# A change to a kernel

A Trainium2 kernel in Tile for eight cores. Each change is traced through the code before it is run; then its result is given, and at the end why.

## The inputs

From the reference program:

~~~python
D_MODEL = 1024
BATCH = 1
SEQ = 1024
DEPTH = 1
DEC_BATCH = 1
DEC_SEQ = 256
PAST_LEN = 128
D_PLE = 256
D_CONV = D_MODEL // 2
D_RWKV = D_MODEL // 2
HEAD_SIZE = 64
N_HEADS = D_RWKV // HEAD_SIZE
LORA_W = 64
LORA_A = 64
LORA_G = 128
D_FF = 11 * D_MODEL // 4
NORM_EPS = 1e-6
GN_EPS = HEAD_SIZE * 1e-5
IN_SIZES = (D_CONV, D_CONV, D_CONV, D_RWKV, D_RWKV, D_RWKV,
            LORA_W + LORA_A, LORA_W + LORA_A, LORA_G, D_MODEL, D_MODEL)
IN_COLS = sum(IN_SIZES)
kernel_name = 'hybrid_bidir_conv_rwkv7_encoder'
_drawn_inputs = setup_float32
def setup_float32(seed: int = 0) -> dict:
    key = jax.random.key(0)
    ks = iter(jax.random.split(key, 48))
    L = DEPTH
    def nrm(shape, scale):
        return scale * jax.random.normal(next(ks), shape, jnp.float32)
    def gain(shape):
        return 1.0 + nrm(shape, 0.05)
    return {
        'x_prompt': nrm((BATCH, SEQ, D_MODEL), 1.0),
        'x_sample': nrm((DEC_BATCH, DEC_SEQ, D_MODEL), 1.0),
        'p_prompt': nrm((DEPTH, BATCH, SEQ, D_PLE), 1.0),
        'p_sample': nrm((DEPTH, DEC_BATCH, DEC_SEQ, D_PLE), 1.0),
        'norm_mix_pre': gain((L, D_MODEL)),
        'norm_mix_post': gain((L, D_MODEL)),
        'norm_ffn_pre': gain((L, D_MODEL)),
        'norm_ffn_post': gain((L, D_MODEL)),
        'norm_ple_post': gain((L, D_MODEL)),
        'w_in': nrm((L, D_MODEL, IN_COLS), D_MODEL ** -0.5),
        'conv_w': nrm((L, 3, D_CONV), 3 ** -0.5),
        'conv_b': nrm((L, D_CONV), 0.02),
        'w_branch_a': nrm((L, D_CONV, D_MODEL), D_CONV ** -0.5),
        'shift_mu': jax.random.uniform(next(ks), (L, 2, LORA_W + LORA_A), jnp.float32, 0.2, 0.8),
        'decay_w0': -3.0 + nrm((L, 2, D_RWKV), 1.5),
        'decay_w2': nrm((L, 2, LORA_W, D_RWKV), 0.1),
        'iclr_a0': nrm((L, 2, D_RWKV), 0.5),
        'iclr_a2': nrm((L, 2, LORA_A, D_RWKV), LORA_A ** -0.5),
        'gate_g2': nrm((L, LORA_G, D_RWKV), LORA_G ** -0.5),
        'k_k': 0.85 + nrm((L, D_RWKV), 0.05),
        'k_a': 1.0 + nrm((L, D_RWKV), 0.05),
        'r_k': nrm((L, N_HEADS, HEAD_SIZE), 0.1),
        'gn_w': gain((L, D_RWKV)),
        'gn_b': nrm((L, D_RWKV), 0.02),
        'w_branch_b': nrm((L, D_RWKV, D_MODEL), D_RWKV ** -0.5),
        'w_out': nrm((L, D_MODEL, D_MODEL), D_MODEL ** -0.5),
        'w_up': nrm((L, D_MODEL, 2 * D_FF), D_MODEL ** -0.5),
        'ffn_conv_w': nrm((L, 3, 2 * D_FF), 3 ** -0.5),
        'ffn_conv_b': nrm((L, 2 * D_FF), 0.02),
        'w_down': nrm((L, D_FF, D_MODEL), D_FF ** -0.5),
        'w_ple': nrm((L, D_PLE, D_MODEL), D_PLE ** -0.5),
        'w_ple_gate': nrm((L, D_MODEL, D_MODEL), D_MODEL ** -0.5),
    }
def setup_float32(seed=0):
    import zlib
    import numpy as np
    out = dict(_drawn_inputs(seed))
    spreads = {}
    factors = {'conv_b': 4.466,
     'decay_w2': 3.699,
     'k_k': 3.633,
     'k_a': 3.395,
     'gn_w': 3.322,
     'gn_b': 8.0,
     'ffn_conv_b': 3.845}
    for name, (base, spread) in spreads.items():
        noise = np.random.default_rng([zlib.crc32(name.encode()), seed]).standard_normal(out[name].shape)
        drawn = base * np.exp(spread * noise) if base else spread * noise
        out[name] = __import__('jax').numpy.asarray(drawn.astype(out[name].dtype))
    for name, factor in factors.items():
        out[name] = (out[name] * factor).astype(out[name].dtype)
    return out
def setup_inputs():
    return {k: jnp.asarray(v).astype(jnp.bfloat16) for k, v in setup_float32(0).items()}
~~~

## The kernel

This version passes the check below. Parts that the changes do not touch are left out, as marked.

~~~python
import contextlib
import math
import ml_dtypes
import numpy as np
import concourse.bass as bass
from concourse import mybir
from concourse.replica_groups import CoreAddress, get_dma_mask_from_physical, logical_to_physical_core_id
BF = mybir.dt.bfloat16
F32 = mybir.dt.float32
I32 = mybir.dt.int32
ACT = mybir.ActivationFunctionType
ALU = mybir.AluOpType
AX = mybir.AxisListType
P = 128
KO = 8
CDEC = math.exp(-0.5)
UW = 1288
NL = 166
LH = 168
NF = 164
def input_shard_spec():
    h8 = ("core_a", "core_b", "hbm")
# ... lines 23 to 42 left out
    def put(name, a):
        nonlocal off
        a = np.asarray(a, dtype=np.float32).reshape(128, -1)
        cols[name] = (off, off + a.shape[1])
        parts.append(a)
        off += a.shape[1]
# ... lines 49 to 71 left out
def _mask_table():
    m = np.ones((8, 40, 1), dtype=np.float32)
    m[0, 0:2] = 0
    m[7, 2:4] = 0
    m[0, 4:6] = 0
    m[7, 38:40] = 0
    return m.reshape(8 * 40, 1).astype(ml_dtypes.bfloat16)
def kernel(tc, ins, outs):
    nc = tc.nc
    V, S, G, T, SY = nc.vector, nc.scalar, nc.gpsimd, nc.tensor, nc.sync
# ... lines 82 to 84 left out
    CW = ctab.shape[1]
    pid_s = nc.sync.partition_id()
    RG = [list(range(8))]
    def preload(name):
        tc.keep_in_program_order(S.preload_act_table_set(name))
    def tt(eng, out, a, b, op):
        return eng.tensor_tensor(out, a, b, op)
    with (
        tc.sbuf_pool(name="pers", bufs=1) as pp,
        tc.sbuf_pool(name="wts", bufs=1) as wp,
        tc.psum_pool(name="ps", bufs=1) as psp,
        contextlib.ExitStack() as ctx,
    ):
        cyc = [0]
        def psw(shape, dt=F32):
            return psp.tile(shape, dt, name="psw", tag="w", bufs=5)
        def psd(shape, dt=F32):
            return psp.tile(shape, dt, name="psd", tag="d", bufs=3)
        def psx(shape, dt=F32):
            cyc[0] += 1
            return psw(shape, dt) if cyc[0] % 8 < 5 else psd(shape, dt)
        ct = pp.tile([P, CW], BF, name="ct")
        def cc(name):
            a, b = ccol[name]
            return ct[:, a:b]
        ident = cc("ident")
        u_own = pp.tile([P, KO, LH], BF, name="u_own")
        yb = pp.tile([P, 4, NL], BF, name="yb", tag="yb")
        tg = pp.tile([P, 16, NL], BF, name="tg")
        ma = pp.tile([P, KO, NL], BF, name="ma")
        xe = pp.tile([P, KO, LH], BF, name="xe")
        xo = xe[:, :, 1:167]
        pT = pp.tile([P, 2, NF], BF, name="pT")
        vec = pp.tile([P, 58], F32, name="vec")
        fcv = pp.tile([P, 4, 44], F32, name="fcv")
        send = pp.tile([P, 8, NL], BF, name="send")
        recv = pp.tile([P, 8, NL], BF, name="recv")
        bcon = pp.tile([P, 4], F32, name="bcon")
        V.memset(bcon[:, 0:1], 1e-6)
        V.memset(bcon[:, 1:2], -0.5)
        V.memset(bcon[:, 2:3], 64e-5)
        G.memset(send[:], 0.0)
        WB = 5
        wq = []
        def wblk(src3, parts=P, pool=None, tag="wblk", bufs=WB, after=None, eng=None):
            t = (pool or wp).tile([P, 4096], BF, name="wblk", tag=tag, bufs=bufs)
            a, b = src3.shape[1], src3.shape[2]
            if after is not None:
                G.tensor_copy(t[0:1, 0:1], after) if eng is G else S.copy(t[0:1, 0:1], after)
            v = t[0:parts, 0:a * b].rearrange("p (a b) -> p a b", a=a)
            nc.sync.dma_start(out=v, in_=src3)
            return v
        w_in = ins["w_in"][0]
        def win_cols(c0, n):
            return w_in[:, c0:c0 + n].rearrange("(ko ki) n -> ki ko n", ki=P)
        kp_cm = tc.sbuf_pool(name="wkv", bufs=1, side="left")
        kp = kp_cm.__enter__()
        ka_cm = tc.sbuf_pool(name="wkva", bufs=1, side="right")
        ka = ka_cm.__enter__()
        if True:
            uT = kp.tile([P, KO, 1280], BF, name="uT", tag="U20")
            xab = kp.tile([P, 2, 1024], BF, name="xab", tag="X0")
            xa, xb = xab[:, 0, :], xab[0:40, 1, :]
            mk = ka.tile([40, 1], BF, name="mk")
            xpd, xsd = ins["x_prompt"][0], ins["x_sample"][0]
            nc.sync.dma_start(out=xa, in_=xpd[bass.ds(pid_s * 128, 128), :])
            nc.scalar.dma_start(out=ct[:, 0:2 * P], in_=cdram[:, 0:2 * P])
            nc.sync.dma_start(out=xb[0:2, :], in_=xpd[bass.ds((pid_s * 128 + 1022) % 1024, 2), :])
            nc.sync.dma_start(out=xb[2:4, :], in_=xpd[bass.ds((pid_s * 128 + 128) % 1024, 2), :])
            nc.sync.dma_start(out=xb[4:6, :], in_=xsd[bass.ds((pid_s * 32 + 254) % 256, 2), :])
            nc.sync.dma_start(out=xb[6:38, :], in_=xsd[bass.ds(pid_s * 32, 32), :])
            nc.sync.dma_start(out=xb[38:40, :], in_=xsd[bass.ds((pid_s * 32 + 32) % 256, 2), :])
            nc.sync.dma_start(out=mk[:], in_=mdram[bass.ds(pid_s * 40, 40), :])
            v1 = ka.tile([64, P], BF, name="v1")
            nc.scalar.dma_start(out=v1[0:8, :], in_=ins["norm_mix_pre"][0].rearrange("(r c) -> r c", c=P))
            nc.scalar.dma_start(out=v1[56:58, :], in_=ins["shift_mu"][0])
            wA = kp.tile([P, KO, 576], BF, name="wA", tag="W10")
            nc.scalar.dma_start(out=wA[:, :, 192:576], in_=win_cols(3072, 384))
            preload("natural_log_exp_and_others")
            xs = kp.tile([P, 10, 1024], BF, name="xs", tag="B20")
            for i in range(10):
                src = ins["x_prompt"][0, 128 * i:128 * (i + 1), :] if i < 8 else ins["x_sample"][0, 128 * (i - 8):128 * (i - 7), :]
                nc.sync.dma_start(out=xs[:, i, :], in_=src)
                if i == 1:
                    for q in range(3):
                        nc.sync.dma_start(
                            out=wA[:, :, 64 * q:64 * q + 64],
                            in_=w_in[:, bass.ds(pid_s * 64 + (1536 + 512 * q), 64)].rearrange("(ko ki) n -> ki ko n", ki=P),
                        )
            nc.sync.dma_start(out=ct[:, 2 * P:], in_=cdram[:, 2 * P:])
            for nm, r0, n in (("norm_mix_post", 8, 8), ("norm_ffn_pre", 16, 8),
                              ("norm_ffn_post", 24, 8), ("norm_ple_post", 32, 8), ("conv_b", 52, 4)):
                nc.gpsimd.dma_start(out=v1[r0:r0 + n, :], in_=ins[nm][0].rearrange("(r c) -> r c", c=P))
            nc.gpsimd.dma_start(out=v1[40:52, :], in_=ins["conv_w"][0].rearrange("t (r c) -> (t r) c", c=P))
            hb = kp.tile([P, 5, 64], BF, name="hb")
            for q, nm in enumerate(("k_k", "k_a", "r_k", "gn_w", "gn_b")):
                src = ins[nm][0:1, 0, :] if nm == "r_k" else ins[nm][0:1, :]
                nc.sync.dma_start(out=hb[:, q, :], in_=src.to_broadcast([P, 64]))
            wl2 = ka.tile([P, 2, P], BF, name="wl2")
            brow = ka.tile([P, 2, 2, 64], BF, name="brow")
            V.memset(wl2[:], 0.0)
            V.memset(brow[:], 0.0)
            nc.sync.dma_start(out=wl2[0:64, :, 0:64], in_=ins["decay_w2"][0].rearrange("d k n -> k d n"))
            nc.sync.dma_start(out=wl2[64:128, :, 64:128], in_=ins["iclr_a2"][0].rearrange("d k n -> k d n"))
            nc.sync.dma_start(out=brow[0:1, :, 0, :], in_=ins["decay_w0"][0:1, :, :])
            nc.sync.dma_start(out=brow[0:1, :, 1, :], in_=ins["iclr_a0"][0:1, :, :])
            g2 = ka.tile([P, 64], BF, name="g2")
            nc.sync.dma_start(out=g2[:], in_=ins["gate_g2"][0])
            v2 = ka.tile([44, 4, P], BF, name="v2")
            nc.sync.dma_start(out=v2[:, 0:3, :], in_=ins["ffn_conv_w"][0].rearrange("t (r c) -> r t c", c=P))
            nc.sync.dma_start(out=v2[:, 3, :], in_=ins["ffn_conv_b"][0].rearrange("(r c) -> r c", c=P))
            wz = ka.tile([P, 512], BF, name="wz")
            V.memset(wz[:], 0.0)
            pz = psd([P, 512])
            for _ in range(24):
                T.matmul(pz[:], wz[:, 0:P], wz[:], start=True, stop=True)
            pv = psd([P, 64], BF)
            T.transpose(pv[:, 0:58], v1[0:58, :], ident[0:58, 0:58])
            V.tensor_copy(vec[:], pv[:, 0:58])
            with tc.high_priority():
                V.tensor_scalar(xb, xb, mk[:, 0:1], None, ALU.mult)
            xgs = kp.tile([P, 2, KO, LH], BF, name="xgs", tag="X1")
            xg, sqo = xgs[:, 0], xgs[:, 1]
            gpre = vec[:, 0:8].unsqueeze(2)
            pt = psd([P, KO, P], BF)
            pt2 = psd([P, KO, 40], BF)
            for ko in range(KO):
                V.tensor_scalar(wA[:, ko, 192:576], wA[:, ko, 192:576], vec[:, ko:ko + 1], None, ALU.mult)
            omu = kp.tile([P, 2], F32, name="omu")
            V.tensor_scalar(omu[:], vec[:, 56:58], -1.0, 1.0, ALU.mult, ALU.add)
            with tc.high_priority():
                for ko in range(KO):
                    T.transpose(pt[:, ko, :], xa[:, ko * P:(ko + 1) * P], ident)
                for ko in range(KO):
                    T.transpose(pt2[:, ko, :], xb[:, ko * P:(ko + 1) * P], ident[0:40, 0:40])
                S.copy(xe[:, :, 2:130], pt[:])
                S.copy(xe[:, :, 130:168], pt2[:, :, 2:40])
                V.tensor_copy(xe[:, :, 0:2], pt2[:, :, 0:2])
            ps = psd([P, LH])
            zps = psd([P, 3, LH])
            with tc.high_priority():
                for h in range(2):
                    hs_ = slice(4 * h, 4 * h + 4)
                    tt(V, sqo[:, hs_, :], xe[:, hs_, :], xe[:, hs_, :], ALU.mult)
                for d in range(3):
                    for ko in range(KO):
                        T.matmul(zps[:, d, :], wA[:, ko, 192 + 128 * d:320 + 128 * d], xe[:, ko, :], start=ko == 0, stop=ko == KO - 1)
                    if d == 1:
                        for ko in range(KO):
                            T.matmul(ps[:], cc("ones"), sqo[:, ko, :], start=ko == 0, stop=ko == KO - 1)
            rso = ka.tile([P, LH], F32, name="rso")
            zn = ka.tile([P, 3, LH], F32, name="zn", tag="th", bufs=2)
            zs = ka.tile([P, 3, NF], BF, name="zs")
            zq = ka.tile([P, 2, NF], F32, name="zq", tag="th", bufs=2)
            with tc.high_priority():
                S.activation(rso[:], ps[:], ACT.Ln, bias=bcon[:, 0:1], scale=1.0 / 1024)
                S.activation(rso[:], rso[:], ACT.Exp, scale=-0.5)
                tt(V, zn[:], zps[:], rso[:].unsqueeze(1).to_broadcast([P, 3, LH]), ALU.mult)
                for d in range(2):
                    sh = 1 if d == 0 else 3
                    S.activation(zq[:, d, :], zn[:, d, 2:166], ACT.Copy, scale=omu[:, d:d + 1])
                    V.scalar_tensor_tensor(zs[:, d, :], zn[:, d, sh:sh + NF], vec[:, 56 + d:57 + d], zq[:, d, :], ALU.mult, ALU.add)
                S.activation(zs[0:64, 0:2, :], zs[0:64, 0:2, :], ACT.Tanh)
                S.activation(zs[:, 2, :], zn[:, 2, 2:166], ACT.Tanh, scale=0.5)
                V.tensor_scalar(zs[:, 2, :], zs[:, 2, :], 0.5, 0.5, ALU.mult, ALU.add)
            zr = ka.tile([P, 8, 3, NF], BF, name="zr")
            with tc.collective(replica_groups=RG, shared_outs=[zr[:]], sems=1) as cx:
                (zsem,) = cx.sems
                inc = cx.remote_dma_broadcast_einops(zr[:].rearrange("p r a f -> p r (a f)"), zs[:].rearrange("p a f -> p (a f)"), remote_sem=zsem, repeat="R p f -> S p R f")
                cx.wait_inc(zsem, inc, acquire=[zr[:]])
            wAs = wA
            for ko in range(KO):
                V.tensor_scalar(wA[:, ko, 0:192], wA[:, ko, 0:192], vec[:, ko:ko + 1], None, ALU.mult)
            ss = kp.tile([P, 10], F32, name="ss")
            rs = kp.tile([P, 10], F32, name="rs")
            rkv = kp.tile([P, 10, 3, 64], BF, name="rkv")
            r_ = rkv[:, :, 0, :]
            k_ = rkv[:, :, 1, :]
            v_ = rkv[:, :, 2, :]
            sig = ka.tile([P, 10, 2, 2, 64], BF, name="sig")
            kkr = ka.tile([P, 10, 64], BF, name="kkr")
            kka = ka.tile([P, 10, 64], BF, name="kka")
            k1 = ka.tile([P, 10, 64], BF, name="k1")
            sq = ka.tile([P, 10, 64], F32, name="sq", tag="sq")
            bv = kp.tile([P, 10, 64], BF, name="bv")
            s10 = ka.tile([P, 10], F32, name="s10")
            rk10 = ka.tile([P, 10], F32, name="rk10")
            b10 = kp.tile([P, 10], F32, name="b10")
            nb = ka.tile([P, 10, 2, 64], BF, name="nb")
            kd = ka.tile([P, 10, 2, 64], BF, name="kd")
            nkk = ka.tile([P, 10, 64], BF, name="nkk")
            asig = sig[:, :, :, 1, :]
            eR = kp.tile([P, 4, 10, 2, 64], BF, name="eR", tag="Z")
            PQKR = ka.tile([P, 4, 10, 2, 64], BF, name="PQKR")
            Q2 = kp.tile([P, 10, 2, 64], BF, name="Q2")
            K2 = kp.tile([P, 10, 2, 64], BF, name="K2")
            X = [kp.tile([P, 2, 10, P], BF, name=f"X{q}", tag=f"X{q}") for q in range(2)]
            TT = kp.tile([P, 10, 4, P], BF, name="TT", tag="W10")
            GM = kp.tile([P, 2, 10, 4, P], BF, name="GM", tag="B20")
            def hbc(q, a, b):
                return hb[:, q, :].unsqueeze(1).to_broadcast([P, b - a, 64])
            def p_rkv(i2s):
                pss = []
                for i2 in i2s:
                    for i in (2 * i2, 2 * i2 + 1):
                        junk = ka.tile([P, 1024], BF, name="junk", tag="junk", bufs=1)
                        S.activation(junk[:], xs[:, i, :], ACT.Square, accum_out=ss[:, i:i + 1])
                        pt = psw([P, KO, P], BF)
                        for ko in range(KO):
                            T.transpose(pt[:, ko, :], xs[:, i, ko * P:(ko + 1) * P], ident)
                        V.tensor_copy(uT[:, :, 128 * i:128 * i + P], pt[:])
                    ps = psw([P, 2, 192])
                    for h in range(2):
                        c0 = 128 * (2 * i2 + h)
                        for ko in range(KO):
                            T.matmul(ps[:, h, :], uT[:, ko, c0:c0 + P], wA[:, ko, 0:192], start=ko == 0, stop=ko == KO - 1)
                    pss.append(ps)
                a, b = 2 * i2s[0], 2 * i2s[-1] + 2
                ms2 = ka.tile([P, b - a], F32, name="ms2", tag="ms2", bufs=2)
                V.tensor_scalar(ms2[:], ss[:, a:b], 1.0 / 1024, 1e-6, ALU.mult, ALU.add)
                tt(G, rs[:, a:b], ms2[:], bcon[:, 1:2].to_broadcast([P, b - a]), ALU.pow)
                for i in range(a, b):
                    ro, ri = rkv[:, i, :, :].rearrange("p q n -> p (q n)"), pss[(i - a) // 2][:, i % 2, :]
                    if i % 2:
                        V.tensor_scalar(ro, ri, rs[:, i:i + 1], None, ALU.mult)
                    else:
                        S.activation(ro, ri, ACT.Copy, scale=rs[:, i:i + 1])
            def zl(i, d):
                if i < 8:
                    return zr[:, i, d, 0:128]
                return zsm[:, d, 4 * (i - 8):4 * (i - 7), :].rearrange("p a b -> p (a b)")
            def p_lora(i2s):
                for i2 in i2s:
                    ps = psw([P, 2, 2, 128]) if i2 < 2 else psd([P, 2, 2, 128])
                    for h in range(2):
                        for d in range(2):
                            T.matmul(ps[:, h, d, :], zl(2 * i2 + h, d), wl2[:, d, :], start=True, stop=False)
                            T.matmul(ps[:, h, d, :], cc("ones"), brow[:, d, :, :].rearrange("p a b -> p (a b)"), start=False, stop=True)
                    th = ka.tile([P, 512], F32, name="th", tag="th", bufs=2)
                    S.activation(th[:], ps[:].rearrange("p a b c -> p (a b c)"), ACT.Tanh, scale=0.5)
                    V.tensor_scalar(sig[:, 2 * i2:2 * i2 + 2].rearrange("p i d a n -> p (i d a n)"),
                                    th[:], 0.5, 0.5, ALU.mult, ALU.add)
            def p_kk(a, b):
                n = b - a
                kr = kkr[:, a:b, :]
                tt(V, kr, k_[:, a:b], hbc(0, a, b), ALU.mult)
                tt(V, sq[:, a:b, :], kr, kr, ALU.mult)
                V.tensor_reduce(s10[:, a:b], sq[:, a:b, :], AX.X, ALU.add)
                V.tensor_scalar(s10[:, a:b], s10[:, a:b], 1e-24, None, ALU.max)
                tt(G, rk10[:, a:b], s10[:, a:b], bcon[:, 1:2].to_broadcast([P, n]), ALU.pow)
                tt(V, kr, kr, rk10[:, a:b].unsqueeze(2).to_broadcast([P, n, 64]), ALU.mult)
                V.tensor_scalar(nkk[:, a:b, :], kr, -1.0, None, ALU.mult)
                tt(V, kka[:, a:b, :], k_[:, a:b], hbc(1, a, b), ALU.mult)
                tt(V, k1[:, a:b, :], k_[:, a:b], kka[:, a:b, :], ALU.subtract)
            def p_dec(a, b):
                for i0 in range(a, b, 4):
                    n = min(4, b - i0)
                    for q, (nm, sc) in enumerate((("tri_i", -CDEC), ("tri_x", -CDEC), ("tri_s", -CDEC))):
                        ps = psw([P, 4, 2, 64])
                        for d in range(2):
                            T.matmul(ps[:, 0:n, d, :], cc(nm + str(d)), sig[:, i0:i0 + n, d, 0, :], start=True, stop=True)
                        dst = eR[:, q, i0:i0 + n].rearrange("p i d n -> p (i d n)")
                        srcp = ps[:, 0:n].rearrange("p i d n -> p (i d n)")
                        S.activation(dst, srcp, ACT.Exp, scale=sc)
                        if q == 0:
                            S.activation(eR[:, 3, i0:i0 + n].rearrange("p i d n -> p (i d n)"), srcp, ACT.Exp, scale=CDEC)
            def p_prod(a, b):
                for d in range(2):
                    tt(V, nb[:, a:b, d, :], nkk[:, a:b], asig[:, a:b, d, :], ALU.mult)
                    tt(V, PQKR[:, 0, a:b, d, :], nb[:, a:b, d, :], eR[:, 3, a:b, d, :], ALU.mult)
                    tt(V, kd[:, a:b, d, :], kka[:, a:b], asig[:, a:b, d, :], ALU.mult)
                    tt(V, kd[:, a:b, d, :], kd[:, a:b, d, :], k1[:, a:b], ALU.add)
                    tt(V, PQKR[:, 1, a:b, d, :], kd[:, a:b, d, :], eR[:, 3, a:b, d, :], ALU.mult)
                    tt(V, PQKR[:, 2, a:b, d, :], kkr[:, a:b], eR[:, 1, a:b, d, :], ALU.mult)
                    tt(V, PQKR[:, 3, a:b, d, :], r_[:, a:b], eR[:, 0, a:b, d, :], ALU.mult)
            def p_tt(a, b):
                for c2 in range(a // 2, b // 2):
                    pt = psw([P, 2, 4, P], BF)
                    for h in range(2):
                        for q in range(4):
                            T.transpose(pt[:, h, q, :], PQKR[:, q, 2 * c2 + h].rearrange("p d n -> p (d n)"), ident)
                    if c2 % 2:
                        S.copy(TT[:, 2 * c2:2 * c2 + 2], pt[:])
                    else:
                        V.tensor_copy(TT[:, 2 * c2:2 * c2 + 2], pt[:])
            def p_gram(c):
                for d in range(2):
                    sl = slice(64 * d, 64 * d + 64)
                    ps = psw([P, 4, P])
                    rhs = TT[sl, c, 2:4, :].rearrange("p q t -> p (q t)")
                    T.matmul(ps[:, 0:2, :].rearrange("p q t -> p (q t)"), TT[sl, c, 0, :], rhs, start=True, stop=True)
                    T.matmul(ps[:, 2:4, :].rearrange("p q t -> p (q t)"), TT[sl, c, 1, :], rhs, start=True, stop=True)
                    gmo, pso = GM[:, d, c].rearrange("p q t -> p (q t)"), ps[:].rearrange("p q t -> p (q t)")
                    if c >= 4 and d == 1:
                        S.copy(gmo, pso)
                        tt(V, gmo, gmo, cc("mask1"), ALU.mult)
                    elif c >= 4:
                        tt(V, gmo, pso, cc("mask0"), ALU.mult)
                    elif (c + d) % 2 == 0:
                        tt(V, gmo, pso, cc("mask" + str(d)), ALU.mult)
                    else:
                        S.copy(gmo, pso)
                        tt(G, gmo, gmo, cc("mask" + str(d)), ALU.mult)
            p_rkv((0,))
            p_rkv((1,))
            p_rkv((2,))
            p_kk(0, 4)
            p_rkv((3,))
            p_rkv((4,))
            zsm = ka.tile([P, 3, 8, 32], BF, name="zsm")
            for d in range(3):
                S.copy(zsm[:, d, :, :], zr[:, :, d, 132:164])
            p_lora((0, 1, 2, 3, 4))
            p_dec(0, 4)
            p_kk(4, 10)
# ... lines 400 to 404 left out
            p_gram(1)
            p_gram(2)
            p_gram(3)
            p_tt(4, 10)
            for h in range(2):
                hs_ = slice(4 * h, 4 * h + 4)
                tt(G, xg[:, hs_, :], xe[:, hs_, :], gpre[:, hs_, :].to_broadcast([P, 4, LH]), ALU.mult)
                tt(V, u_own[:, hs_, :], xg[:, hs_, :], rso[:].unsqueeze(1).to_broadcast([P, 4, LH]), ALU.mult)
            pv2 = psd([P, 4, 64], BF)
            for q in range(4):
                T.transpose(pv2[:, q, 0:44], v2[:, q, :], ident[0:44, 0:44])
            V.tensor_copy(fcv[:], pv2[:, :, 0:44])
            pa_ = ka.tile([P, 256], BF, name="pa_")
            pb_ = ka.tile([32, 256], BF, name="pb_")
            nc.sync.dma_start(out=pa_[:], in_=ins["p_prompt"][0, 0])
            nc.sync.dma_start(out=pb_[:], in_=ins["p_sample"][0, 0])
            G.memset(pT[:], 0.0)
            pt = psd([P, 2, 160], BF)
            for q in range(2):
                T.transpose(pt[:, q, 0:128], pa_[:, q * P:(q + 1) * P], ident)
                T.transpose(pt[:, q, 128:160], pb_[:, q * P:(q + 1) * P], ident[0:32, 0:32])
            V.tensor_copy(pT[:, :, 0:128], pt[:, :, 0:128])
            V.tensor_copy(pT[:, :, 132:164], pt[:, :, 128:160])
            wg = [wblk(win_cols(3456 + 512 * q, 512), after=rkv[0:1, 4, 0, 0:1]) for q in range(4)]
            wc = [wblk(win_cols(512 * q, 512), after=rkv[0:1, 4, 0, 0:1] if q == 0 else None) for q in range(3)]
            wa = []
            def f_conv(j):
                ps = psd([P, 3, LH])
                for q in range(3):
                    for ko in range(KO):
                        T.matmul(ps[:, q, :], wc[q][:, ko, 128 * j:128 * j + 128], u_own[:, ko, :], start=ko == 0, stop=ko == KO - 1)
                hs = kp.tile([P, LH], F32, name="hs", tag="hs", bufs=2)
                cv = kp.tile([P, LH], F32, name="cv", tag="cv", bufs=2)
                tm = kp.tile([P, NL], F32, name="tm", tag="tm", bufs=2)
                S.copy(hs[:], ps[:, 0, :])
                tt(V, cv[:], ps[:, 2, :], hs[:], ALU.mult)
                S.activation(tm[:], cv[:, 1:167], ACT.Identity, bias=vec[:, 52 + j:53 + j], scale=vec[:, 44 + j:45 + j])
                V.scalar_tensor_tensor(tm[:], cv[:, 0:166], vec[:, 40 + j:41 + j], tm[:], ALU.mult, ALU.add)
                V.scalar_tensor_tensor(tm[:], cv[:, 2:168], vec[:, 48 + j:49 + j], tm[:], ALU.mult, ALU.add)
                tt(V, yb[:, j, :], ps[:, 1, 1:167], tm[:], ALU.mult)
            def f_gate(o0):
                no = min(3, 16 - o0)
                ps = psd([P, 3, NL])
                for o in range(o0, o0 + no):
                    for ko in range(KO):
                        T.matmul(ps[:, o - o0, :], wg[o // 4][:, ko, 128 * (o % 4):128 * (o % 4) + 128], u_own[:, ko, 1:167], start=ko == 0, stop=ko == KO - 1)
                S.activation(tg[:, o0:o0 + no, :], ps[:, 0:no, :], ACT.Tanh, scale=0.5)
            def f_ba(o0):
                if not wa:
                    wa.append(wblk(ins["w_branch_a"][0].rearrange("(ko ki) n -> ki ko n", ki=P)))
                no = min(3, 8 - o0)
                ps = psd([P, 3, NL])
                for o in range(o0, o0 + no):
                    for ko in range(4):
                        T.matmul(ps[:, o - o0, :], wa[0][:, ko, 128 * o:128 * o + 128], yb[:, ko, :], start=ko == 0, stop=ko == 3)
                V.scalar_tensor_tensor(ma[:, o0:o0 + no, :], tg[:, o0:o0 + no, :], 1.0, ps[:, 0:no, :], ALU.add, ALU.mult)
# ... lines 461 to 468 left out
            gt = kp.tile([P, 10, 64], BF, name="gt")
            for a, b in ((0, 8), (8, 10)):
                ps = psw([P, 8, 64])
                for i in range(a, b):
                    T.matmul(ps[:, i - a, :], zl(i, 2), g2[:], start=True, stop=True)
                S.copy(gt[:, a:b, :], ps[:, 0:b - a, :])
            rk = ka.tile([P, 10, 64], BF, name="rk", tag="junk", bufs=1)
            rkf = ka.tile([P, 10, 64], F32, name="rkf", tag="sq")
# ... lines 477 to 479 left out
            V.tensor_reduce(b10[:], rkf[:], AX.X, ALU.add)
            tt(G, bv[:], v_, b10[:].unsqueeze(2).to_broadcast([P, 10, 64]), ALU.mult)
            tt(G, bv[:], bv[:], hbc(4, 0, 10), ALU.add)
            tt(G, bv[:], bv[:], gt[:], ALU.mult)
            tt(G, gt[:], gt[:], hbc(3, 0, 10), ALU.mult)
            wmd = kp.tile([P, 10, 2], F32, name="wmd")
            ps = psw([P, 10, 2])
            def step_of(c, d):
                if d == 0:
                    return c
                return 7 - c if c < 8 else 17 - c
            for d in range(2):
                for c in range(10):
                    T.matmul(ps[64 * d:64 * d + 64, step_of(c, d), :], sig[:, c, d, 0, :], cc("ind" + str(d)), start=True, stop=True)
            S.activation(wmd[:], ps[:], ACT.Exp, scale=-CDEC)
            AA = kp.tile([P, 4, 2, 10, P], BF, name="AA", tag="U20")
            Ab = [AA[:, q] for q in range(2)]
            ATb = [AA[:, 2 + q] for q in range(2)]
            cgs = ((0, 4), (4, 4), (8, 2))
            for c0, n in cgs:
                for d in range(2):
                    ps = psw([P, 4, P], BF)
                    for c in range(c0, c0 + n):
                        T.transpose(ps[:, c - c0, :], GM[:, d, c, 0, :], ident)
                    if d == 0:
                        S.copy(Ab[0][:, d, c0:c0 + n, :], ps[:, 0:n, :])
# ... lines 506 to 513 left out
            ka_cm.__exit__(None, None, None)
            wup = ctx.enter_context(tc.sbuf_pool(name="wup", bufs=1, side="right", reuse_waits="tile"))
            for j in range(7):
                Xi, Xo = X[j % 2], X[(j + 1) % 2]
                Ai, Ao = Ab[j % 2], Ab[(j + 1) % 2]
                ATo = ATb[j % 2]
                def AT(d, c):
                    return GM[:, d, c, 0, :] if j == 0 else ATb[(j + 1) % 2][:, d, c, :]
# ... lines 522 to 546 left out
            XF = X[1]
            for f in fills[:-3]:
                f()
            zpo = kp.tile([P, 5, 640], F32, name="zpo", tag="Z")
# ... lines 551 to 555 left out
            Sst = kp.tile([P, 10, 64], BF, name="Sst")
            Sall = kp.tile([P, 10, 64], BF, name="Sall")
            def put_s(j):
                S.copy(Sall[0:64, j, :], Sst[0:64, j, :])
                G.tensor_copy(Sall[64:128, 7 - j if j < 8 else 8, :], Sst[64:128, j, :])
            yo = kp.tile([P, 10, 64], BF, name="yo", tag="X0")
            st6 = kp.tile([P, 10, 6], F32, name="st6")
            mv = kp.tile([P, 10, 2], F32, name="mv")
            rv = kp.tile([P, 10, 1], F32, name="rv")
            m2 = kp.tile([P, 10, 1], F32, name="m2")
# ... lines 566 to 597 left out
            def p_re(c0, n):
                ps = psw([P, 4, P])
                T.matmul(ps[:, 0:n, :], ident, TT[:, c0:c0 + n, 3, :], start=True, stop=False)
                for d in range(2):
                    for c in range(c0, c0 + n):
                        T.matmul(ps[64 * d:64 * d + 64, c - c0, :], XF[:, d, c, 0:64], GM[:, d, c, 1, :], start=False, stop=c == c0 + n - 1)
                S.copy(Re[:, c0:c0 + n, :], ps[:, 0:n, :])
            groups = ((0, 1, 6, 7), (8, 9), (2, 3, 4, 5))
            pout = []
            def p_out1(cs):
                ps = psw([P, 4, 64])
                pout.append(ps)
                for i, c in enumerate(cs):
                    o = ps[:, i, :]
                    T.matmul(o, GM[:, 0, c, 3, :], v_[:, c, :], start=i == 0, stop=False)
                    T.matmul(o, GM[:, 1, c, 3, :], v_[:, c, :], start=False, stop=False)
                    T.matmul(o, GM[:, 0, c, 1, :], XF[:, 0, c, 64:128], start=False, stop=False)
                    T.matmul(o, GM[:, 1, c, 1, :], XF[:, 1, c, 64:128], start=False, stop=False)
# ... lines 616 to 628 left out
                def grp(ap):
                    if cs[0] == 0:
                        return ap[:, 0:8, :].rearrange("p (x y) o -> p x y o", y=2)[:, 0::3]
                    return ap[:, cs[0]:cs[-1] + 1, :]
# ... lines 633 to 674 left out
        for q in range(5):
            t = wup.tile([P, 2, KO, 256], BF, name="wu", tag="wu", bufs=5)
# ... lines 677 to 680 left out
        with tc.collective(replica_groups=RG, shared_outs=[recv[:]], sems=1) as cx:
            (rsem,) = cx.sems
            inc = cx.remote_dma_broadcast_einops(recv[:], send[:], remote_sem=rsem, rearrange="R p S f -> S p R f")
            cx.wait_inc(rsem, inc, acquire=[recv[:]], expected_ns=3000)
        with tc.sbuf_pool(name="post", bufs=1, side="left", reuse_waits="tile") as fp:
            mg = fp.tile([P, KO, NL], BF, name="mg")
            recv2 = fp.tile([P, 4, NL], BF, name="recv2")
# ... lines 688 to 690 left out
            for q in range(5, 11):
                if q < 9:
                    if q % 2:
                        t2 = fp.tile([P, 2, 2, KO, 256], BF, name="wu2", tag="big", bufs=2)
# ... lines 695 to 697 left out
                else:
                    t = wup.tile([P, 2, KO, 256], BF, name="wu", tag="wu", bufs=5)
# ... lines 700 to 703 left out
            for o0 in range(0, 8, 3):
# ... lines 705 to 710 left out
                tt(V, mg[:, o0:o0 + no, :], mg[:, o0:o0 + no, :], ma[:, o0:o0 + no, :], ALU.add)
            def expn(out, in_, scale=1.0 / 1024):
                S.activation(out, in_, ACT.Ln, bias=bcon[0:out.shape[0], 0:1], scale=scale)
                S.activation(out, out, ACT.Exp, scale=-0.5)
            x1 = fp.tile([P, KO, NL], F32, name="x1")
            mm = fp.tile([P, KO, NL], F32, name="mm")
            sqs = fp.tile([P, 3, KO, NL], BF, name="sqs")
            sxx = fp.tile([P, NL], F32, name="sxx")
            u2 = fp.tile([P, KO, NL], BF, name="u2")
# ... lines 720 to 742 left out
            rr = fp.tile([P, NL], F32, name="rr")
            rr2 = fp.tile([P, NL], F32, name="rr2")
            t2 = fp.tile([P, NL], F32, name="t2")
# ... lines 746 to 760 left out
            def kq(q):
                return {}
            hid = fp.tile([P, 22, NF], BF, name="hid")
# ... lines 764 to 768 left out
            for j in range(22):
# ... lines 770 to 774 left out
                for g in range(2):
                    cj = 22 * g + j
                    t = fp.tile([P, NF], F32, name=f"h{g}", tag=f"h{g}", bufs=3)
# ... lines 778 to 781 left out
                ge = fp.tile([P, NF], F32, name="ge", tag="ge", bufs=3)
# ... lines 783 to 785 left out
            ev = fp.tile([P, 8, 1024], BF, name="ev", tag="big", bufs=2)
            evs = fp.tile([P, 8, 256], BF, name="evs", tag="big", bufs=2)
            s32 = fp.tile([P, P], F32, name="s32")
# ... lines 789 to 791 left out
            gpl = fp.tile([P, 1280], BF, name="gpl")
# ... lines 793 to 813 left out
            x2b = fp.tile([P, KO, P], BF, name="x2b")
            x2s = fp.tile([P, 2, 4, 32], BF, name="x2s")
# ... lines 816 to 822 left out
            pw = fp.tile([P, 1280], BF, name="pw")
# ... lines 824 to 841 left out
            tq = fp.tile([P, 1280], BF, name="tq")
            tu = fp.tile([P, 1280], BF, name="tu")
            fin = fp.tile([P, 1280], BF, name="fin")
            jk = fp.tile([P, 512], BF, name="jk")
            sa = fp.tile([P, 4], F32, name="sa")
            st = fp.tile([P, 2], F32, name="st")
            r3 = fp.tile([P, 2], F32, name="r3")
# ... lines 849 to 864 left out
            with tc.collective(replica_groups=RG, shared_outs=[ev[:], evs[:]], sems=5) as cx:
                def send(parts):
                    for arm in tc.SwitchCoreId([mybir.EngineType.Pool]):
# ... lines 868 to 873 left out
                        if rank == 0 and len(parts) > 1:
                            cx.wait_entry_barrier(synchronizes=[])
                        for sem, t, ds, fs in parts:
                            if rank == 0:
                                cx.wait_inc(sem, sum(m.bit_count() for m in masks[1:]), acquire=[t[:, 1:8, ds]])
                            else:
                                cx.remote_dma(t[:, rank, ds], fin[:, fs], remote_sem=sem, pid=dst.pnc, routing_id=dst.rid, dma_engine_mask=masks[rank])
# ... lines 881 to 908 left out
~~~

## The check

Each version is built for the chip and then run in the instruction-level simulator with its race detector on. The run must end, and the outputs must be finite and agree with the reference within bounds. A version can fail by a data race, a semaphore race, a deadlock, NaN or inf, wrong values, a read of memory that it has not written, or a refusal by the build. The simulator fills memory that was never written with NaN and refuses most reads of bytes that still belong to an earlier tile. Tile gives a tile its slot at its first write; tiles of one tag take their slots in the order in which the code first writes them, while other ready work may be reordered; a deadlock over slots is found when the kernel is built.

## Change 1, to the kernel above

~~~diff
--- before.py
+++ after.py
@@ -142,7 +142,7 @@
         ka_cm = tc.sbuf_pool(name="wkva", bufs=1, side="right")
         ka = ka_cm.__enter__()
         if True:
-            uT = kp.tile([P, KO, 1280], BF, name="uT", tag="U20")
+            uG = kp.tile([P, 8, KO, LH], BF, name="uG", tag="U20")
             xab = kp.tile([P, 2, 1024], BF, name="xab", tag="X0")
             xa, xb = xab[:, 0, :], xab[0:40, 1, :]
             mk = ka.tile([40, 1], BF, name="mk")
@@ -161,16 +161,11 @@
             wA = kp.tile([P, KO, 576], BF, name="wA", tag="W10")
             nc.scalar.dma_start(out=wA[:, :, 192:576], in_=win_cols(3072, 384))
             preload("natural_log_exp_and_others")
-            xs = kp.tile([P, 10, 1024], BF, name="xs", tag="B20")
-            for i in range(10):
-                src = ins["x_prompt"][0, 128 * i:128 * (i + 1), :] if i < 8 else ins["x_sample"][0, 128 * (i - 8):128 * (i - 7), :]
-                nc.sync.dma_start(out=xs[:, i, :], in_=src)
-                if i == 1:
-                    for q in range(3):
-                        nc.sync.dma_start(
-                            out=wA[:, :, 64 * q:64 * q + 64],
-                            in_=w_in[:, bass.ds(pid_s * 64 + (1536 + 512 * q), 64)].rearrange("(ko ki) n -> ki ko n", ki=P),
-                        )
+            for q in range(3):
+                nc.sync.dma_start(
+                    out=wA[:, :, 64 * q:64 * q + 64],
+                    in_=w_in[:, bass.ds(pid_s * 64 + (1536 + 512 * q), 64)].rearrange("(ko ki) n -> ki ko n", ki=P),
+                )
             nc.sync.dma_start(out=ct[:, 2 * P:], in_=cdram[:, 2 * P:])
             for nm, r0, n in (("norm_mix_post", 8, 8), ("norm_ffn_pre", 16, 8),
                               ("norm_ffn_post", 24, 8), ("norm_ple_post", 32, 8), ("conv_b", 52, 4)):
@@ -220,6 +215,17 @@
                 S.copy(xe[:, :, 2:130], pt[:])
                 S.copy(xe[:, :, 130:168], pt2[:, :, 2:40])
                 V.tensor_copy(xe[:, :, 0:2], pt2[:, :, 0:2])
+            with tc.collective(replica_groups=RG, shared_outs=[uG[:]], sems=1) as cx:
+                (usem,) = cx.sems
+                with tc.high_priority():
+                    inc = cx.remote_dma_broadcast_einops(uG[:].rearrange("p r a f -> p r (a f)"), xe[:].rearrange("p a f -> p (a f)"), remote_sem=usem, repeat="R p f -> S p R f")
+                cx.wait_inc(usem, inc, acquire=[uG[:]], expected_ns=7000)
+            sso = ka.tile([P, 2], F32, name="sso")
+            junk = ka.tile([P, 1024], BF, name="junk", tag="junk", bufs=1)
+            zsb = ka.tile([P, 3 * NF + 2], BF, name="zs")
+            S.activation(junk[:], xa, ACT.Square, accum_out=sso[:, 0:1])
+            V.tensor_scalar(sso[:, 1:2], sso[:, 0:1], 1.0 / 1024, 1e-6, ALU.mult, ALU.add)
+            tt(G, zsb[:, 3 * NF:3 * NF + 2].bitcast(F32), sso[:, 1:2], bcon[:, 1:2], ALU.pow)
             ps = psd([P, LH])
             zps = psd([P, 3, LH])
             with tc.high_priority():
@@ -234,7 +240,7 @@
                             T.matmul(ps[:], cc("ones"), sqo[:, ko, :], start=ko == 0, stop=ko == KO - 1)
             rso = ka.tile([P, LH], F32, name="rso")
             zn = ka.tile([P, 3, LH], F32, name="zn", tag="th", bufs=2)
-            zs = ka.tile([P, 3, NF], BF, name="zs")
+            zs = zsb[:, 0:3 * NF].rearrange("p (a f) -> p a f", a=3)
             zq = ka.tile([P, 2, NF], F32, name="zq", tag="th", bufs=2)
             with tc.high_priority():
                 S.activation(rso[:], ps[:], ACT.Ln, bias=bcon[:, 0:1], scale=1.0 / 1024)
@@ -247,16 +253,27 @@
                 S.activation(zs[0:64, 0:2, :], zs[0:64, 0:2, :], ACT.Tanh)
                 S.activation(zs[:, 2, :], zn[:, 2, 2:166], ACT.Tanh, scale=0.5)
                 V.tensor_scalar(zs[:, 2, :], zs[:, 2, :], 0.5, 0.5, ALU.mult, ALU.add)
-            zr = ka.tile([P, 8, 3, NF], BF, name="zr")
-            with tc.collective(replica_groups=RG, shared_outs=[zr[:]], sems=1) as cx:
+            zrb = ka.tile([P, 8, 3 * NF + 2], BF, name="zr")
+            zr = zrb[:, :, 0:3 * NF].rearrange("p r (a f) -> p r a f", a=3)
+            rsg = zrb[:, :, 3 * NF:3 * NF + 2].bitcast(F32)
+            with tc.collective(replica_groups=RG, shared_outs=[zrb[:]], sems=1) as cx:
                 (zsem,) = cx.sems
-                inc = cx.remote_dma_broadcast_einops(zr[:].rearrange("p r a f -> p r (a f)"), zs[:].rearrange("p a f -> p (a f)"), remote_sem=zsem, repeat="R p f -> S p R f")
-                cx.wait_inc(zsem, inc, acquire=[zr[:]])
+                inc = cx.remote_dma_broadcast_einops(zrb[:], zsb[:], remote_sem=zsem, repeat="R p f -> S p R f")
+                cx.wait_inc(zsem, inc, acquire=[zrb[:]], expected_ns=1500)
             wAs = wA
             for ko in range(KO):
                 V.tensor_scalar(wA[:, ko, 0:192], wA[:, ko, 0:192], vec[:, ko:ko + 1], None, ALU.mult)
-            ss = kp.tile([P, 10], F32, name="ss")
-            rs = kp.tile([P, 10], F32, name="rs")
+            rss = kp.tile([P, 2, 2], F32, name="rss")
+            uS = kp.tile([P, 2, KO, P], BF, name="uS", tag="X0")
+            sqS = kp.tile([P, 2, KO, P], BF, name="sqS", tag="Z")
+            psS = psd([P, 2])
+            for h in range(2):
+                S.copy(uS[:, h].rearrange("p k (r t) -> p k r t", r=4), uG[:, 4 * h:4 * h + 4, :, 134:166].rearrange("p r k t -> p k r t"))
+                tt(V, sqS[:, h], uS[:, h], uS[:, h], ALU.mult)
+                for ko in range(KO):
+                    T.matmul(psS[:, h:h + 1], sqS[:, h, ko, :], cc("ones")[:, 0:1], start=ko == 0, stop=ko == KO - 1)
+            V.tensor_scalar(rss[:, 0, :], psS[:], 1.0 / 1024, 1e-6, ALU.mult, ALU.add)
+            tt(G, rss[:, 1, :], rss[:, 0, :], bcon[:, 1:2].to_broadcast([P, 2]), ALU.pow)
             rkv = kp.tile([P, 10, 3, 64], BF, name="rkv")
             r_ = rkv[:, :, 0, :]
             k_ = rkv[:, :, 1, :]
@@ -283,39 +300,28 @@
             GM = kp.tile([P, 2, 10, 4, P], BF, name="GM", tag="B20")
             def hbc(q, a, b):
                 return hb[:, q, :].unsqueeze(1).to_broadcast([P, b - a, 64])
-            def p_rkv(i2s):
-                pss = []
-                for i2 in i2s:
-                    for i in (2 * i2, 2 * i2 + 1):
-                        junk = ka.tile([P, 1024], BF, name="junk", tag="junk", bufs=1)
-                        S.activation(junk[:], xs[:, i, :], ACT.Square, accum_out=ss[:, i:i + 1])
-                        pt = psw([P, KO, P], BF)
-                        for ko in range(KO):
-                            T.transpose(pt[:, ko, :], xs[:, i, ko * P:(ko + 1) * P], ident)
-                        V.tensor_copy(uT[:, :, 128 * i:128 * i + P], pt[:])
-                    ps = psw([P, 2, 192])
-                    for h in range(2):
-                        c0 = 128 * (2 * i2 + h)
-                        for ko in range(KO):
-                            T.matmul(ps[:, h, :], uT[:, ko, c0:c0 + P], wA[:, ko, 0:192], start=ko == 0, stop=ko == KO - 1)
-                    pss.append(ps)
-                a, b = 2 * i2s[0], 2 * i2s[-1] + 2
-                ms2 = ka.tile([P, b - a], F32, name="ms2", tag="ms2", bufs=2)
-                V.tensor_scalar(ms2[:], ss[:, a:b], 1.0 / 1024, 1e-6, ALU.mult, ALU.add)
-                tt(G, rs[:, a:b], ms2[:], bcon[:, 1:2].to_broadcast([P, b - a]), ALU.pow)
-                for i in range(a, b):
-                    ro, ri = rkv[:, i, :, :].rearrange("p q n -> p (q n)"), pss[(i - a) // 2][:, i % 2, :]
+            def p_rkv(i2):
+                ps = psw([P, 2, 192])
+                for h in range(2):
+                    i = 2 * i2 + h
+                    for ko in range(KO):
+                        lhs = uG[:, i, ko, 2:130] if i < 8 else uS[:, i - 8, ko, :]
+                        T.matmul(ps[:, h, :], lhs, wA[:, ko, 0:192], start=ko == 0, stop=ko == KO - 1)
+                for h in range(2):
+                    i = 2 * i2 + h
+                    ro = rkv[:, i, :, :].rearrange("p q n -> p (q n)")
+                    sc = rsg[:, i, :] if i < 8 else rss[:, 1, i - 8:i - 7]
                     if i % 2:
-                        V.tensor_scalar(ro, ri, rs[:, i:i + 1], None, ALU.mult)
+                        V.tensor_scalar(ro, ps[:, h, :], sc, None, ALU.mult)
                     else:
-                        S.activation(ro, ri, ACT.Copy, scale=rs[:, i:i + 1])
+                        S.activation(ro, ps[:, h, :], ACT.Copy, scale=sc)
             def zl(i, d):
                 if i < 8:
                     return zr[:, i, d, 0:128]
                 return zsm[:, d, 4 * (i - 8):4 * (i - 7), :].rearrange("p a b -> p (a b)")
             def p_lora(i2s):
                 for i2 in i2s:
-                    ps = psw([P, 2, 2, 128]) if i2 < 2 else psd([P, 2, 2, 128])
+                    ps = psd([P, 2, 2, 128])
                     for h in range(2):
                         for d in range(2):
                             T.matmul(ps[:, h, d, :], zl(2 * i2 + h, d), wl2[:, d, :], start=True, stop=False)
@@ -385,12 +391,12 @@
                     else:
                         S.copy(gmo, pso)
                         tt(G, gmo, gmo, cc("mask" + str(d)), ALU.mult)
-            p_rkv((0,))
-            p_rkv((1,))
-            p_rkv((2,))
+            p_rkv(0)
+            p_rkv(1)
             p_kk(0, 4)
-            p_rkv((3,))
-            p_rkv((4,))
+            p_rkv(2)
+            p_rkv(3)
+            p_rkv(4)
             zsm = ka.tile([P, 3, 8, 32], BF, name="zsm")
             for d in range(3):
                 S.copy(zsm[:, d, :, :], zr[:, :, d, 132:164])
@@ -408,7 +414,7 @@
             p_tt(4, 10)
             for h in range(2):
                 hs_ = slice(4 * h, 4 * h + 4)
-                tt(G, xg[:, hs_, :], xe[:, hs_, :], gpre[:, hs_, :].to_broadcast([P, 4, LH]), ALU.mult)
+                tt(V, xg[:, hs_, :], xe[:, hs_, :], gpre[:, hs_, :].to_broadcast([P, 4, LH]), ALU.mult)
                 tt(V, u_own[:, hs_, :], xg[:, hs_, :], rso[:].unsqueeze(1).to_broadcast([P, 4, LH]), ALU.mult)
             pv2 = psd([P, 4, 64], BF)
             for q in range(4):
@@ -425,7 +431,7 @@
                 T.transpose(pt[:, q, 128:160], pb_[:, q * P:(q + 1) * P], ident[0:32, 0:32])
             V.tensor_copy(pT[:, :, 0:128], pt[:, :, 0:128])
             V.tensor_copy(pT[:, :, 132:164], pt[:, :, 128:160])
-            wg = [wblk(win_cols(3456 + 512 * q, 512), after=rkv[0:1, 4, 0, 0:1]) for q in range(4)]
+            wg = [wblk(win_cols(3456 + 512 * q, 512), after=rkv[0:1, 4, 0, 0:1] if q else None) for q in range(4)]
             wc = [wblk(win_cols(512 * q, 512), after=rkv[0:1, 4, 0, 0:1] if q == 0 else None) for q in range(3)]
             wa = []
             def f_conv(j):
~~~

### Trace

1. The hunks, in order.
 - `uT` becomes `uG` [128,8,8,168], tag U20.
 - `xs` (tag B20) and its ten loads go. The three `wA` loads stay on `nc.sync`.
 - A new collective broadcasts `xe` into `uG` on `usem`. `sso`, one `junk` and `zsb` (494 columns) appear, with an own-row square sum and a pow.
 - `zs`, `zr` and `rsg` become views of `zsb` and `zrb`; the z broadcast carries two more columns.
 - `ss`, `rs` and `ms2` go. `rss`, `uS` (tag X0), `sqS` (tag Z) and `psS` (PSUM tag d) come.
 - `p_rkv` reads `uG`/`uS`; `p_lora` uses `psd` only; the call order changes.
 - `xg` moves from `G` to `V`; `wg[0]` loses its `after`.

2. Does `uG` hold the right columns? `xe[:, :, 2:130]` comes from `pt`, the transpose of `xa`, which is prompt rows 128·pid on. `xe[:, :, 130:168]` comes from `pt2` columns 2:40. Own sample rows are `xb[6:38]`, so they land at 130+4=134 up to 166. Block i=0 reads `uG[:, 0, ko, 2:130]`, block 5 reads rank 5's tokens 640..767, block 7 reads 896..1023. For h=0 the copy takes ranks 0..3, columns 134:166, four times 32 = 128 tokens; for h=1 it takes ranks 4..7, tokens 128..255. `mk` changes only rows 0:6 and 38:40 of `xb` (`_mask_table`), outside these ranges. The indices agree with the removed `xs` blocks.

3. Are shapes legal? `uS[:, h]` split as `p k (r t) -> p k r t` is [128,8,4,32]; the input permuted to `p k r t` is the same shape, a partition plus three free dims. The broadcast flattens 8·168=1344 columns on both ends, 2688 bytes per rank. Shapes close.

4. Is the fp32 tail aligned and written? In `zsb` it starts at 492·2=984 bytes, a multiple of 4. In `zrb` the rank pitch is 988=4·247, so rank 7's tail is at 7·988+984=7900, again a multiple of 4. The Trainium skill's SBUF page asks for element alignment, which holds. The view has one fp32 per rank, so `rsg[:, i, :]` is [128,1], legal as a per-partition scalar. Columns 0:492 are written by the `zs` lines (d=0, 1 and 2, all partitions), the last two by `tt(G, zsb[...].bitcast(F32), ...)`. All 494 columns sent have a writer before the send.

5. Are the scales those of the same tokens? `sso[:, 0:1]` sums squares of `xa`, row p being prompt token 128·rank+p. `rsg[:, i, :]` therefore scales output row p of block i, since the matmul's stationary columns are those tokens. The value is (sum/1024+1e-6)^-0.5, as before. For samples, `sqS[:, h, ko, :]` against one column of `cc("ones")` gives [128 tokens,1], summed over eight `ko`. That table's contents are in left-out lines; the existing `ps` use with scale 1/1024 fixes them as ones. Gain remains in `wA[:, ko, 0:192]`, multiplied by `vec` before `p_rkv`. Squares now rounded to bf16 average over 1024 terms; the loss is small.

6. Can `psS` groups destroy each other? Column 0 runs ko=0..7, then column 1 starts. Per the Trainium skill's PSUM page a first-matmul flag clears bits over the bank, not data, and group 0 is already complete. `V.tensor_scalar` reads both after the second ends. `p_rkv`'s `ps` is 2·192·4=1536 bytes, one bank, with sequential groups again; the `S` and `V` evacuations of one bank are serialized by Tile. No conflict.

7. Can a PSUM slot cycle form? Tag d has 3 slots, in write order pz, pv, pt, pt2, zps/ps, psS, five lora tiles. pt2 takes pz's slot after the dummy matmuls. zps and ps wait for pv and pt, read by `vec` and `xe` copies. psS waits on pt2, read by `xe` copies. Lora i2=0 needs a slot drained by `zn`, `rso` or `rss`, none of which needs lora. The last, i2=4, waits for a `th` activation; tag th has two slots whose earlier tiles `zn` and `zq` are consumed by `zs`. No cycle.

8. SBUF tags. X0: `xab`, then `uS`, then `X[0]`, then `yo`. `xab`'s last readers are the transposes and the new Square on `xa`; neither waits for `uS`. `uS` is 4096 bytes, last read by `p_rkv(4)`. Z: `sqS` (4096 bytes) precedes `eR` in `p_dec`; it drains into `psS`. U20: `uG`, then `AA`; `uG`'s last reader is `p_rkv`. B20 now has only `GM`. The junk tag is `junk`, then `rk`. Each earlier tile drains without a later one.

9. Do remote writes race? `shared_outs=[uG[:]]` declares the target and `cx.wait_inc(usem, inc, acquire=[uG[:]])` precedes every read. The source `xe` has no later writer in printed lines. `usem` and `zsem` belong to separate contexts, and each core's u send takes its data only from its own `xe`. Could a DMA transpose run against remote traffic? The printed DMAs are all plain. The z send additionally waits for the pow, which needs only `xa`.

10. Space. Growth: U20 20480→21504 (+1024), `zr` +32, `rss` and `sso` +64; minus 128 for `ss`/`rs`, 64 for `ms2`: about +928 bytes. Printed tiles, padded to 32: pers without `ct` 21632, `ct` about 4500 (table left out), wblk 40960, wkv about 95000, wkva about 50100: near 212200 of about 212800. Does it overflow? Left-out lines may hold tiles that share a tag or not, so the total cannot be formed. This stays an open risk.

11. Neighbours. `xg` on `V` has SBUF inputs on partition 0, both legal. `wg[0]` without `after` is the first tile of tag wblk, in a fresh slot written wholly by its DMA. `p_kk(0, 4)` needs blocks 0..3, given by `p_rkv(0)` and `p_rkv(1)`. `hb`, `bcon` and `ident` keep their writers. The left-out stretches could name a removed `ss`, `rs` or `xs`; nothing printed does. The deciding send internals are builder behaviour.

12. Weighing: no certain fault was met. The riskiest new access is the read of `uG` filled by other cores, closed by `cx.wait_inc(usem, inc, acquire=[uG[:]])`; the space margin of step 10 is the remaining doubt. The forecast is a pass.

Verdict before the run: it passes the check (chance of passing: 76 in 100).

### Result

The version produced NaN or inf.

~~~text
concourse.bass_interp.WorkerFailure: Worker process crashed during simulation: 3 (exit code 1), 6 (exit code 1)
Worker 3 raised bass_rust.NonfiniteError: zs_243 has 1 nan elements, 0.0015814777327935222%
(The other workers' errors are in this exception's `raised`, and on stderr.)
~~~

## Trying a fix

Worker 3 names `zs_243`: 1 NaN in 0.0015814777%, or 1 of 63232 = 128·494 elements, the whole `zsb` tile counted as bf16. `tt(G, zsb[:, 3 * NF:3 * NF + 2].bitcast(F32), ...)` stores a finite fp32 scale in the last two bf16 columns. Its low 16 mantissa bits form column 492; when bits 7 to 14 there are all ones, that half reads as bf16 NaN or inf. The broadcast then reads `zsb[:]` as bf16. The change's packed tail set this off; steps 4 and 5 considered alignment, writers and value. With 128 such halves per core, about one in 256 is non-finite. While the send reads it as bf16, the tail must hold real bf16 numbers. A rounded part plus its remainder does that, keeps about 16 bits, and one fp32 add rebuilds the scale. `rsg` is the only other packed view printed.

~~~diff
--- before.py
+++ after.py
@@ -221,10 +221,12 @@
                     inc = cx.remote_dma_broadcast_einops(uG[:].rearrange("p r a f -> p r (a f)"), xe[:].rearrange("p a f -> p (a f)"), remote_sem=usem, repeat="R p f -> S p R f")
                 cx.wait_inc(usem, inc, acquire=[uG[:]], expected_ns=7000)
-            sso = ka.tile([P, 2], F32, name="sso")
+            sso = ka.tile([P, 8], F32, name="sso")
             junk = ka.tile([P, 1024], BF, name="junk", tag="junk", bufs=1)
             zsb = ka.tile([P, 3 * NF + 2], BF, name="zs")
             S.activation(junk[:], xa, ACT.Square, accum_out=sso[:, 0:1])
             V.tensor_scalar(sso[:, 1:2], sso[:, 0:1], 1.0 / 1024, 1e-6, ALU.mult, ALU.add)
-            tt(G, zsb[:, 3 * NF:3 * NF + 2].bitcast(F32), sso[:, 1:2], bcon[:, 1:2], ALU.pow)
+            tt(G, sso[:, 2:3], sso[:, 1:2], bcon[:, 1:2], ALU.pow)
+            V.tensor_copy(zsb[:, 3 * NF:3 * NF + 1], sso[:, 2:3])
+            tt(V, zsb[:, 3 * NF + 1:3 * NF + 2], sso[:, 2:3], zsb[:, 3 * NF:3 * NF + 1], ALU.subtract)
             ps = psd([P, LH])
             zps = psd([P, 3, LH])
@@ -256,9 +258,10 @@
             zrb = ka.tile([P, 8, 3 * NF + 2], BF, name="zr")
             zr = zrb[:, :, 0:3 * NF].rearrange("p r (a f) -> p r a f", a=3)
-            rsg = zrb[:, :, 3 * NF:3 * NF + 2].bitcast(F32)
+            rsg = sso[:].unsqueeze(2)
             with tc.collective(replica_groups=RG, shared_outs=[zrb[:]], sems=1) as cx:
                 (zsem,) = cx.sems
                 inc = cx.remote_dma_broadcast_einops(zrb[:], zsb[:], remote_sem=zsem, repeat="R p f -> S p R f")
                 cx.wait_inc(zsem, inc, acquire=[zrb[:]], expected_ns=1500)
+            tt(V, rsg, zrb[:, :, 3 * NF:3 * NF + 1], zrb[:, :, 3 * NF + 1:3 * NF + 2], ALU.add)
             wAs = wA
             for ko in range(KO):
~~~

Both tail columns are now finite bf16 values before the send, and every receiver reads them as bf16 before the fp32 add. The add waits through `acquire=[zrb[:]]` and overwrites `sso` only after its local readers. `sso` grows from 8 to 32 bytes, the size it was already padded to, so space stays equal. The scale error is near 2^-17. A fault that the NaN hid, in the `uG` exchange or slot reuse, is the main remaining risk; a pass is likely. Chance of passing: 82 in 100.

The patched version passed the check.

The passing run confirms that, with the scale sent as a bf16 part and a bf16 remainder, the broadcast tile stays finite and the outputs stay within bounds; the patched version was not run on a chip. The patch removes the values that the check refuses; it removes no fault that a chip would meet. It gives up some fp32 bits of the prompt scales. The new `V` add waits for the z exchange ahead of the `wA` scaling in code order, and reusing `sso` was not tested alone.

## Why change 1 failed

The rule fits the message: the elements of a tile that a checked read covers in the tile's own dtype must be finite in that dtype, whatever their bytes mean in another. Before the change `zs` held only values written as bf16, and the row scales stayed in the fp32 tile `rs` on each core and were never sent. Which access was checked is not printed; the send is likely.

On a chip the broadcast would move the bytes unchanged and `rsg` would read back the same fp32, so only the checker objects.

The trace in hindsight. Step 4 went wrong: "Is the fp32 tail aligned and written?" It checked the offsets 984 and 7900 and the writers, which are right, and closed there. It took bytes viewed as F32 at both ends to be harmless in between. The printed code shows otherwise: `zsb` is allocated `BF`, the pow's output is a `bitcast(F32)`, and the send does not cast back. With 1024 low halves over eight cores, and about one 16-bit pattern in 258 a NaN, a hit was nearly sure, and the check names NaN or inf as a failure.

Step 5 treated the scale only as fp32 and did not ask either. Step 12 went wrong in its weighing: it named the read of `uG` as the riskiest new access and forecast a pass, while the tile that failed was `zsb`. Step 10 left its space doubt open; the patched version adds no tile, widens `sso` only within its padding, and passed the build, so the layout fits. Its 21632 bytes for the pers pool leave out `bcon`; padded to 32 it brings the sum to 21664, which does not change the outcome. The other recounted sums stand: 1536, 988, 7900, +928.

To carry over. When a change packs fp32 bytes into a bf16 tile through a bitcast and some instruction then reads those bytes as bf16, ask how many halves can read as NaN or inf under the non-finite check; alignment and a writer for every byte are not enough.
